# A change to a kernel

A Trainium2 kernel in raw Bass. Each change is traced through the code before it is run; then its result is given, and at the end why.

## The inputs

From the reference program:

~~~python
D_MODEL = 2048
BATCH = 1
SEQ = 256
DEPTH = 1
D_CONV = D_MODEL // 2
CONV_WIDTH = 3
N_HEADS = 16
N_KV_HEADS = 4
HEAD_DIM = 64
D_ATTN = N_HEADS * HEAD_DIM
D_KV = N_KV_HEADS * HEAD_DIM
WINDOW = 128
BLOCK = 128
ROPE_THETA = 10000.0
N_BRANCH = 2
D_FF = 5632
EPS = 1e-6
SPLIT_SIZES = (D_CONV, D_CONV, D_CONV, D_ATTN, D_KV, D_KV, D_MODEL, D_MODEL)
SPLIT_POINTS = tuple(int(p) for p in np.cumsum(SPLIT_SIZES)[:-1])
D_IN_PROJ = int(sum(SPLIT_SIZES))
D_MIX = D_MODEL
CONV_CH = D_MIX // 2
N_Q_HEADS = (D_MIX - CONV_CH) // HEAD_DIM
N_KV_HEADS_2 = 2
GQA_GROUP = N_Q_HEADS // N_KV_HEADS_2
ATTN_CH = N_Q_HEADS * HEAD_DIM
KV_CH = N_KV_HEADS_2 * HEAD_DIM
IN_COLS = 2 * CONV_CH + ATTN_CH + 2 * KV_CH
CONV_K = 31
ROT_DIM = HEAD_DIM // 4
ROPE_THETA_2 = 500000.0
N_KEYS = 128
N_EXPERTS = N_KEYS * N_KEYS
PEER_HEADS = 8
PEER_KEY_DIM = 256
PEER_HALF = PEER_KEY_DIM // 2
PEER_TOPK = 16
PEER_CHUNK = 128
_drawn_inputs = setup_inputs
def setup_inputs(seed=0):
    out = dict(first_inputs(seed))
    for name, value in second_inputs(seed + 1).items():
        if name != "x":
            out[name + "_2"] = value
    return out
def setup_inputs(seed=0):
    import zlib
    import numpy as np
    out = dict(_drawn_inputs(seed))
    spreads = {}
    factors = {'b_gate': 4.656,
     'sink_logits': 8.0,
     'norm1_g_2': 2.89,
     'conv_ln_g_2': 13.504,
     'conv_ln_b_2': 13.058,
     'q_norm_g_2': 7.602,
     'k_norm_g_2': 8.0,
     'attn_sinks_2': 164.902,
     'conv_dw_b_2': 6.001,
     'norm2_g_2': 5.788}
    for name, (base, spread) in spreads.items():
        noise = np.random.default_rng([zlib.crc32(name.encode()), seed]).standard_normal(out[name].shape)
        drawn = base * np.exp(spread * noise) if base else spread * noise
        out[name] = __import__('jax').numpy.asarray(drawn.astype(out[name].dtype))
    for name, factor in factors.items():
        out[name] = (out[name] * factor).astype(out[name].dtype)
    return out
~~~

## The kernel

This version passes the check below. Parts that the changes do not touch are left out, as marked.

~~~python
from contextlib import ExitStack
import numpy as np
import concourse.bass as bass
from concourse import mybir
F32 = mybir.dt.float32
F32R = mybir.dt.float32r
BF16 = mybir.dt.bfloat16
I32 = mybir.dt.int32
U32 = mybir.dt.uint32
ALU = mybir.AluOpType
ACT = mybir.ActivationFunctionType
AX = mybir.AxisListType
D = 2048
S = 256
EPS = 1e-6
# ... lines 16 to 26 left out
N_CONST = _columns(CONSTS, [("ident", 128), ("mean", 128), ("mask1", 512), ("mask2", 512), ("cos", 128),
                            ("sin", 128), ("invf", 8), ("iota", 128)])
N_PARAM = _columns(PARAMS, [("cw1", 24), ("fw", 264), ("fb", 88), ("bg", 32), ("b2", 16), ("cw2", 248), ("cb2", 8),
                            ("lng", 8), ("lnb", 8)])
def constants():
# ... lines 32 to 47 left out
    put("iota", np.tile(np.arange(128), (128, 1)))
    return c
class Engine:
# ... lines 51 to 63 left out
    def do(self, fn, *marks):
        self.wait(*marks)
        self.n += 1
        self.queue.append(lambda e: fn(e).then_inc(self.sem, 1))
        return (self.sem, self.n)
    def dma(self, fn, landing, *marks):
        self.wait(*marks)
        landing[1] += 16
        self.queue.append(lambda e: fn(e).then_inc(landing[0], 16))
# ... lines 73 to 80 left out
def _program(nc, a, out, ctx):
    def sem(name):
        return ctx.enter_context(nc.semaphore(name))
    PE, DV, AC, PO, SP = [Engine(sem("s_" + n)) for n in ("pe", "dve", "act", "pool", "sp")]
# ... lines 85 to 103 left out
    GB = at("GB", [128, D])
# ... lines 105 to 107 left out
    XX = at("XX", [128, 16, 2, S], F32R)
    XH, XL = XX[:, :, 0, :], XX[:, :, 1, :]
    STAGE = at("STAGE", [128, 16, S], offset=base[0])
    FH = at("FH", [128, 16, S], F32R)
    UF = at("UF", [128, 16, S], offset=base[0])
    FL = at("FL", [128, 16, S], F32R)
    arena = base[0]
    def over(name, shape, where, dt=F32):
        return at(name, shape, dt, offset=arena + where)
    K = 1024
    QT = over("QT", [128, 8, S], 0)
    KT = over("KT", [128, 4, S], 8 * K)
    V1 = over("V1", [128, 2, 256], 12 * K)
    GA = over("GA", [128, 16, S], 14 * K)
    GT = over("GT", [128, 4, S], 30 * K)
    AV = [over(f"AV{i}", [128, 4, S], 4 * K * i) for i in range(2)]
    GV = [over(f"GV{i}", [128, 4, S], 8 * K + 4 * K * i) for i in range(2)]
    GB1 = over("GB1", [128, D], 16 * K)
    JUNK = over("JUNK", [128, 2, 512], 34 * K)
    ZF = [over(f"ZF{i}", [128, 4, S], 24 * K + 4 * K * i) for i in range(2)]
    BF = over("BF", [128, 2, S], 32 * K)
    QT2 = QT
    KT2 = over("KT2", [128, 2, S], 8 * K)
    V2 = over("V2", [128, 2, 128], 10 * K)
    PT2 = over("PT2", [128, 2, 16, 128], 11 * K)
    Z2 = over("Z2", [128, 2, 1280], 11 * K)
    KD2 = over("KD2", [128, 2, 2, 128], 21 * K)
    HP = over("HP", [128, 8, 286], 27 * K)
    SG = over("SG", [128, 4, S], 36 * K)
    SUB = over("SUB", [128, 2, 16, 128], 0)
# ... lines 138 to 144 stand in the diff
          over("GM2", [128, 16, S], 16 * K)[:]]
    HB = over("HB", [128, 4, S], 32 * K)
    GOH = over("GOH", [128, 2, 4, 3, 32, 2], 36 * K, BF16)
    EQ = over("EQ", [128, 2, 4, 32, 2], 39 * K, BF16)
    OH2 = at("OH2", [128, 2, 4, 128, 2], BF16, offset=gb_at)
    TG = at("TG", [128, 128, 3, 2], BF16, offset=gb_at + 4 * K)
    TR = at("TR", [128, 2, S], offset=gb_at + 6 * K)
    mask1_at = const_at + 4 * CONSTS["mask1"][0]
    BP = at("BP", [128, 2, S], offset=const_at + 4 * CONSTS["mask2"][0])
    TAB = at("TAB", [128, 2, S], BF16, offset=mask1_at)
    KEYS2 = at("KEYS2", [128, 128, 2], BF16, offset=mask1_at + K)
    PS = ctx.enter_context(nc.psum_tensor("PS", [128, 4096], F32))
    def bank(i):
        return PS[:, 512 * i:512 * i + 512]
    def const(name):
        o, n = CONSTS[name]
        return CONST[:, o:o + n]
# ... lines 162 to 164 left out
    ident = const("ident")
# ... lines 166 to 169 left out
    l_ident, l_const, l_par, l_small, l_gb, l_gb1, l_bi, l_gb2, l_keys, l_out = [landing("l_" + n) for n in (
        "ident", "const", "par", "small", "gb", "gb1", "bi", "gb2", "keys", "out")]
# ... lines 172 to 207 left out
    for u0 in (4, 0):
        for g in range(4):
            units.extend((a["w_out_2"][g, u0 + u], 1024) for u in range(4))
# ... lines 211 to 213 left out
    for way, c in order:
# ... lines 215 to 220 left out
        for g in range(4):
            units.extend((a["peer_v"][g, 8 * c + u], 1024) for u in range(8))
    landed, hi_done, lo_done, mm_done = [], [], [], []
    def prepare(n):
        while len(hi_done) <= min(n, len(units) - 1):
            i = len(hi_done)
            while len(landed) <= min(i + NRAW - 1, len(units) - 1):
# ... lines 228 to 235 left out
            hi_done.append(AC.do(lambda e, raw=raw, hi=hi: e.activation(hi, raw, ACT.Copy), landed[i], used))
            lo_done.append(DV.do(lambda e, raw=raw, hi=hi, lo=lo: e.tensor_tensor(
                lo, raw, hi.bitcast(F32), ALU.subtract), hi_done[i], landed[i], used))
    background = []
    beside = []
    evacuations = []
    rate = [1]
    owed = [0]
    def advance(gens):
        while gens:
            try:
                next(gens[0])
                return
            except StopIteration:
                gens.pop(0)
    def step():
        advance(evacuations)
        advance(beside)
        owed[0] += rate[0]
        while owed[0] >= 1:
            owed[0] -= 1
            advance(background)
# ... lines 258 to 260 left out
    def together(*gens):
        gens = list(gens)
        while gens:
# ... lines 264 to 269 left out
    def settle():
        while evacuations:
            advance(evacuations)
    def flush():
        settle()
        while background or beside:
            advance(background)
            advance(beside)
    groups = [0]
    acc_free = [None, None]
    def product(by_token, nk, xh, xl, ready, k0=0, width=512):
        pair = groups[0] % 2
        groups[0] += 1
        banks = [bank(2 * pair), bank(2 * pair + 1)]
        for u in range(nk // 2):
            if u == 3:
                settle()
            i = len(mm_done)
            prepare(i + LOOK)
            hi = HI[:, i % NHI, 0:2 * width].rearrange("p (k n) -> p k n", k=2)
            lo = LO[:, i % NHI, 0:2 * width].rearrange("p (k n) -> p k n", k=2)
            first, last = u == 0, u == nk // 2 - 1
            def fn(e, u=u, hi=hi, lo=lo, first=first, last=last):
                if by_token:
                    for t in range(2):
                        o = banks[t][:, 0:width]
                        for k in range(2):
                            x, y = (z[:, k0 + 2 * u + k, 128 * t:128 * t + 128] for z in (xh, xl))
                            f, l = first and k == 0, last and k == 1
                            e.matmul(o, x, hi[:, k, :], start=f, stop=False, skip_group_check=True)
                            e.matmul(o, x, lo[:, k, :], start=False, stop=False, skip_group_check=True)
                            m = e.matmul(o, y, hi[:, k, :], start=False, stop=l, skip_group_check=True)
                    return m
                for c in range(width // 128):
                    o = banks[c // 2][:, 256 * (c % 2):256 * (c % 2) + 256]
                    for k in range(2):
                        x, y = (z[:, k0 + 2 * u + k, :] for z in (xh, xl))
                        h, w = (z[:, k, 128 * c:128 * c + 128] for z in (hi, lo))
                        f, l = first and k == 0 and c % 2 == 0, last and k == 1 and c % 2 == 1
                        e.matmul(o, h, x, start=f, stop=False, skip_group_check=True)
                        e.matmul(o, h, y, start=False, stop=False, skip_group_check=True)
                        m = e.matmul(o, w, x, start=False, stop=l, skip_group_check=True)
                return m
            mm_done.append(PE.do(fn, hi_done[i], lo_done[i], acc_free[pair] if first else None,
                                 ready(k0 + 2 * u + 1)))
            step()
        return pair, banks, mm_done[-1]
    sum_free = {}
    def product_both(ready, dst, rest, free):
        pair = groups[0] % 2
        groups[0] += 1
        halves = PS[:, 1024 * pair:1024 * pair + 1024].rearrange("p (c h s) -> p c h s", c=2, h=2)
        for u in range(4):
# ... lines 323 to 328 left out
            def fn(e, u=u, hi=hi, lo=lo):
                for c in range(2):
                    o = bank(2 * pair + c)
                    w = slice(128 * c, 128 * c + 128)
                    for k in range(4):
                        e.matmul(o, hi[:, k, w], XX[:, 4 * u + k, :, :].rearrange("p h s -> p (h s)"),
                                 start=u == 0 and k == 0, stop=False, skip_group_check=True)
                    for k in range(4):
                        m = e.matmul(o[:, 0:S], lo[:, k, w], XH[:, 4 * u + k, :], start=False, stop=u == 3 and k == 3,
                                     skip_group_check=True)
                return m
# ... lines 340 to 344 left out
        acc_free[pair] = sum_free[id(rest)] = m_sum = DV.do(lambda e: e.tensor_tensor(
            dst, halves[:, :, 0, :], rest[:], ALU.add), m, m_rest, free())
# ... lines 347 to 362 left out
    def rstd(ss, inv_n, v, y, m):
        m1 = DV.do(lambda e: e.tensor_scalar(v, ss, inv_n, EPS, ALU.mult, ALU.add), m)
# ... lines 365 to 381 left out
    def scale_of_both(m):
# ... lines 383 to 385 left out
        m1 = m = rstd(ss[:, 0:2], 1.0 / D, v, y1, m)
# ... lines 387 to 401 left out
    def normed(scale_and_mark, gb, m_g, free, m_id=None):
# ... lines 403 to 408 left out
        for q in range(4):
# ... lines 410 to 412 left out
            for t in range(2):
                i, b, fr = spare()
                def fn(e, q=q, t=t, b=b):
                    for j in range(4):
                        c = 128 * (4 * q + j)
                        m = e.transpose(b[:, 128 * j:128 * j + 128], UN[:, t, c:c + 128], ident)
                    return m
# ... lines 420 to 429 left out
    def split(dh, dl, src, *m):
        mh = AC.do(lambda e: e.activation(dh, src, ACT.Copy), *m)
        ml = DV.do(lambda e: e.tensor_tensor(dl, src, dh.bitcast(F32), ALU.subtract), mh, *m)
        return [mh, ml]
    def two(b):
        return b.rearrange("p (c s) -> p c s", c=2)
    def attention(nkv, q_tok, k_tok, v_tok, qt_, kt_, sc, pt, mask, sink, at0, m_in, res_box, on_pool):
        per = 8 // nkv
        m_q, m_k = [], []
        for t in range(2):
            for g in range(2):
                i, b, fr = spare()
                def fn(e, t=t, g=g, b=b):
                    for j in range(4):
                        c = 128 * (4 * g + j)
                        m = e.transpose(b[:, 128 * j:128 * j + 128], q_tok[:, t, c:c + 128], ident)
                    return m
# ... lines 447 to 453 left out
            def fn(e, t=t, b=b):
                for j in range(nkv):
                    m = e.transpose(b[:, 128 * j:128 * j + 128], k_tok[:, t, j, :], ident)
                return m
# ... lines 458 to 466 left out
        pt_read = [None, None]
# ... lines 468 to 470 left out
        def score(qt, g):
            mx = stats[qt][0]
            m_add = []
            for r in range(2):
                i, b, fr = spare()
                def fn(e, r=r, b=b):
                    for j in range(2):
                        h = 2 * g + j
                        m = e.matmul(b[:, 256 * j:256 * j + 256], qt_[64 * r:64 * r + 64, h, 128 * qt:128 * qt + 128],
                                     kt_[64 * r:64 * r + 64, h // per, :], start=True, stop=True,
                                     skip_group_check=True)
                    return m
# ... lines 483 to 509 left out
        def turn_over(qt, g):
            got = []
            for kb in range(2):
                i, b, fr = spare()
                def fn(e, kb=kb, b=b):
                    for j in range(4):
                        m = e.transpose(b[:, 128 * j:128 * j + 128], sc[:, 4 * g + j, 128 * kb:128 * kb + 128], ident)
                    return m
# ... lines 518 to 522 left out
                else:
                    t_free[i] = DV.do(lambda e, d=d, src=src: e.tensor_copy(d, src), m, pt_read[g // 2])
                got.append(t_free[i])
            m_t[g] = got
        def values(qt, half):
            i, b, fr = spare()
            def fn(e):
                for h0 in range(4 * half, 4 * half + 4, per):
                    kv = h0 // per
                    c = 128 * (h0 - 4 * half)
                    for r in range(2):
                        for kb in range(2):
                            rhs = pt[:, kb, 2 * h0:2 * h0 + 2 * per, :].rearrange("p (h r) s -> p r h s", r=2)[:, r]
                            m = e.matmul(b[64 * r:64 * r + 64, c:c + 128 * per], v_tok[:, kb, 64 * kv:64 * kv + 64],
                                         rhs, start=kb == 0, stop=kb == 1, skip_group_check=True)
                return m
            pt_read[half] = m = PE.do(fn, fr, m_t[2 * half], m_t[2 * half + 1])
            h, l = (z[:, at0 + 4 * half:at0 + 4 * half + 4, 128 * qt:128 * qt + 128] for z in (FH, FL))
            t_free[i] = sp = split(h, l, b.rearrange("p (k s) -> p k s", k=4), m, res_box.get("dst_free"))
# ... lines 542 to 572 left out
        res_box["pt_read"] = pt_read[1]
# ... lines 574 to 576 left out
    x_ready, m_un, m_un_read = normed(scale_of(1, m_ssq[0]), GB, m_gb, None, m_ident)
# ... lines 578 to 582 left out
    cosv, sinv = (const(n).rearrange("p (t c) -> p t c", t=2) for n in ("cos", "sin"))
    m_rope = []
    def rope(dst, src, t, nh, m):
        c = cosv[:, t, :].unsqueeze(1).to_broadcast([128, nh, 64])
        s = sinv[:, t, :].unsqueeze(1)
        w = turn[:, 0:64 * nh].rearrange("p (h d) -> p h d", d=64)
        before = m_rope[-1] if m_rope else None
        m1 = DV.do(lambda e: e.tensor_tensor(dst, src, c, ALU.mult), m, m_un_read, m_const)
        m2 = DV.do(lambda e: e.tensor_tensor(w[:, :, 0:32], src[:, :, 32:64],
                                             s[:, :, 0:32].to_broadcast([128, nh, 32]), ALU.mult), before)
        m3 = DV.do(lambda e: e.tensor_tensor(w[:, :, 32:64], src[:, :, 0:32],
                                             s[:, :, 32:64].to_broadcast([128, nh, 32]), ALU.mult), before)
        m_rope.append(DV.do(lambda e: e.tensor_tensor(dst, dst, w, ALU.add), m1, m2, m3))
        return m3, m_rope[-1]
    for g in range(2):
        pair, banks, m = product(True, 16, XH, XL, x_ready)
# ... lines 599 to 603 left out
        acc_free[pair] = free
    pair, banks, m = product(True, 16, XH, XL, x_ready)
    free = []
    for t in range(2):
        r, w = rope(k_tok[:, t, :, 0:64], banks[t][:, 0:256].rearrange("p (h d) -> p h d", d=64), t, 4, m)
        m_rope.append(DV.do(lambda e, t=t: e.tensor_copy(k_tok[:, t, :, 64:128], k_tok[:, t, :, 0:64]), w))
        free += [r, AC.do(lambda e, t=t, b=banks[t]: e.activation(V1[:, t, :], b[:, 256:512], ACT.Copy), m, r)]
    acc_free[pair] = free
# ... lines 612 to 614 left out
    background.append(attention(4, q_tok, k_tok, V1, QT, KT, sc1, pt1, const("mask1"), SINK[:, 0, :], 0,
                                [m_rope[-1], free], box1, False))
    CT = GB[:, 0:1024].rearrange("p (c s) -> p c s", c=4)
    PR = GB[:, 1024:2048].rearrange("p (c s) -> p c s", c=4)
    def taps(dst, src, w, c, m):
        ma = DV.do(lambda e: e.scalar_tensor_tensor(out=dst[:, 1:S], in0=src[:, 0:S - 1], scalar=par(w, 3 * c),
                                                    in1=dst[:, 1:S], op0=ALU.mult, op1=ALU.add), m)
        return DV.do(lambda e: e.scalar_tensor_tensor(out=dst[:, 0:S - 1], in0=src[:, 1:S], scalar=par(w, 3 * c + 2),
                                                      in1=dst[:, 0:S - 1], op0=ALU.mult, op1=ALU.add), ma)
    y_conv = []
    m_y = m_gb_read
    for half in range(2):
        pair, banks, m = product(False, 16, XH, XL, x_ready)
        acc_free[pair] = m_ct = [AC.do(lambda e, i=i, b=banks[i]: e.activation(CT[:, 2 * i:2 * i + 2, :], two(b),
                                                                              ACT.Copy), m, m_y) for i in range(2)]
        pair, banks, m = product(False, 16, XH, XL, x_ready)
        acc_free[pair] = m_pr = [DV.do(lambda e, i=i, b=banks[i]: e.tensor_tensor(
            PR[:, 2 * i:2 * i + 2, :], two(b), CT[:, 2 * i:2 * i + 2, :], ALU.mult), m, m_ct, m_y) for i in range(2)]
        m_cv = []
        for c in range(4):
            ct = 4 * half + c
            m1 = AC.do(lambda e, c=c, ct=ct: e.activation(CT[:, c, :], PR[:, c, :], ACT.Copy,
                                                          scale=par("cw1", 3 * ct + 1)), m_pr, m_par)
            m_cv.append(taps(CT[:, c, :], PR[:, c, :], "cw1", ct, m1))
        pair, banks, m = product(False, 16, XH, XL, x_ready)
        acc_free[pair] = m_b = [DV.do(lambda e, i=i, b=banks[i]: e.tensor_tensor(
            CT[:, 2 * i:2 * i + 2, :], two(b), CT[:, 2 * i:2 * i + 2, :], ALU.mult), m, m_cv) for i in range(2)]
        h, l = (z[:, 8 + 4 * half:12 + 4 * half, :] for z in (FH, FL))
        m_y = split(h, l, CT, m_b)
        y_conv.append(m_y)
    m_gb = SP.dma(lambda e: e.dma_start(GB[:], rows(a["norms"][1])), l_gb, m_y)
    def gate(dst, g, banks, m, off, *more):
        return [AC.do(lambda e, c=c: e.activation(dst[:, c, :], two(banks[c // 2])[:, c % 2, :], ACT.Sigmoid,
                                                  bias=par("bg", off + 4 * g + c)), m, m_par, *more)
                for c in range(4)]
    m_ga = []
    for g in range(4):
        pair, banks, m = product(False, 16, XH, XL, x_ready)
        acc_free[pair] = gate(GA[:, 4 * g:4 * g + 4, :], g, banks, m, 0)
        m_ga.append(acc_free[pair])
    m_ya = []
    for g in range(4):
        pair, banks, m = product(False, 8, FH, FL, lambda k: y_conv[(k - 8) // 4], k0=8)
        acc_free[pair] = [DV.do(lambda e, i=i, b=banks[i], d=GA[:, 4 * g + 2 * i:4 * g + 2 * i + 2, :]:
# ... lines 659 to 664 stand in the diff
        pair, banks, m = product(False, 16, XH, XL, x_ready)
        m_g = gate(GT[:], g, banks, m, 16, m_gt)
# ... lines 667 to 672 stand in the diff
        pair, banks, m = product(False, 8, FH, FL, lambda k: [box1[0], box1[1]])
        m_1 = [DV.do(lambda e, i=i, b=banks[i]: e.tensor_tensor(GT[:, 2 * i:2 * i + 2, :], two(b),
                                                                GT[:, 2 * i:2 * i + 2, :], ALU.mult), m, m_g)
               for i in range(2)]
        acc_free[pair] = m_1
# ... lines 678 to 687 stand in the diff
        marks = []
        if last and g == 3:
            root_table()
        for t in range(2):
            d = RES[:, t, 512 * g:512 * g + 512]
            r = DV.do(lambda e, d=d, b=banks[t]: e.tensor_tensor(d, b, d, ALU.add), m, *more)
            marks.append(r)
            if last:
                squares(d, t, g, UN[:, t, 512 * g:512 * g + 512], r, un_free)
        return marks
    m_junk = [None, None]
    def residual_both(banks, m, g, *more):
# ... lines 700 to 705 left out
        for t in range(2):
            r = DV.do(lambda e, t=t: e.tensor_tensor(UN[:, t, c], RES[:, t, c], GB[:, c], ALU.mult), marks[t], m_gb,
# ... lines 708 to 710 left out
    for g in range(4):
        pair, banks, m = product(True, 16, XH, XL, lambda k: mix_ready[k // 4])
        acc_free[pair] = residual(banks, m, g, True, m_x)
    m_x_read = mm_done[-1]
    x_ready, m_un, m_un_read = normed(scale_of(4, m_ssq[0]), GB, m_gb, m_x_read)
    m_gb = SP.dma(lambda e: e.dma_start(GB[:], rows(a["norms"][2])), l_gb, m_un)
    un_free.append(m_un_read)
    m_gb1 = SP.dma(lambda e: e.dma_start(GB1[:], rows(a["norms"][3])), l_gb1, mix_ready)
    def centred(dst, z, c0, ms, free, marks, then):
        for b in range(2):
            srcs = [(c, z[:, c, :]) for c in (2 * b, 2 * b + 1)]
            m = ms[b]
            for c, src in srcs:
                m1 = AC.do(lambda e, c=c, src=src: e.activation(dst[:, c, :], src, ACT.Identity,
                                                                bias=par("fb", c0 + c),
                                                                scale=par("fw", 3 * (c0 + c) + 1)), m, free)
            marks += [taps(dst[:, c, :], src, "fw", c0 + c, m1) for c, src in srcs]
# ... lines 728 to 737 left out
    def rotations():
        nonlocal m_sin, m_cos
        m = DV.do(lambda e: e.tensor_copy(SM[:, 14:16], POSI[:]), m_small)
        for t in range(2):
            m = DV.do(lambda e, t=t: e.tensor_scalar(rot[0][:, t, :], const("invf"), SM[:, 14 + t:15 + t], None,
                                                     ALU.mult), m, m_const)
        yield
        m = DV.do(lambda e: e.tensor_scalar(rot[1], rot[0], 1.0 / TWO_PI, None, ALU.mult), m)
        m = DV.do(lambda e: e.tensor_scalar(rot[1], rot[1], MAGIC, None, ALU.add), m)
        m = DV.do(lambda e: e.tensor_scalar(rot[1], rot[1], MAGIC, None, ALU.subtract), m)
        yield
        for c in (C1, C2, C3):
            m = DV.do(lambda e, c=c: e.scalar_tensor_tensor(out=rot[0], in0=rot[1], scalar=-c, in1=rot[0],
                                                            op0=ALU.mult, op1=ALU.add), m)
        yield
        m = DV.do(lambda e: e.tensor_scalar(rot[2], rot[0], float(np.pi / 2), None, ALU.add), m)
        m = DV.do(lambda e: e.tensor_scalar(rot[3], rot[2], float(np.pi), None, ALU.is_gt), m)
        m = DV.do(lambda e: e.scalar_tensor_tensor(out=rot[2], in0=rot[3], scalar=-TWO_PI, in1=rot[2],
                                                   op0=ALU.mult, op1=ALU.add), m)
        yield
        PI_ = 3.1415925
        m1 = DV.do(lambda e: e.tensor_scalar(rot[0], rot[0], PI_, -PI_, ALU.min, ALU.max), m)
        m2 = DV.do(lambda e: e.tensor_scalar(rot[2], rot[2], PI_, -PI_, ALU.min, ALU.max), m)
        m_sin = AC.do(lambda e: e.activation(rot[4], rot[0], ACT.Sin), m1)
        m_cos = AC.do(lambda e: e.activation(rot[5], rot[2], ACT.Sin), m2)
    background.append(rotations())
    ff_free = [mix_ready, mix_ready]
    zf_free = [mix_ready, mix_ready]
    sum_free[id(BF)] = mix_ready
    m_down = m_y_read
    n_ff = 0
    for n, th in enumerate(thirds):
        act_ready = []
        for q in th:
            av, gv = AV[n_ff % 2], GV[n_ff % 2]
            silu = []
            def first(m, av=av, silu=silu):
                silu.append(AC.do(lambda e: e.activation(av[:], av[:], ACT.Silu), m))
            def second(m, av=av, gv=gv, silu=silu, j=4 * (q - th[0]), i=n_ff % 2, act_ready=act_ready, m_down=m_down):
                m = DV.do(lambda e: e.tensor_tensor(gv[:], gv[:], av[:], ALU.mult), m, silu[0])
                ff_free[i] = split(FH[:, j:j + 4, :], FL[:, j:j + 4, :], gv[:], m, m_down)
                act_ready.append(ff_free[i])
            for i, (dst, c0, then) in enumerate(((av, 4 * q, first), (gv, 44 + 4 * q, second))):
                z, marks = ZF[i], []
                ms = [product_both(x_ready, z[:, 2 * b:2 * b + 2, :], BF, lambda i=i: zf_free[i]) for b in range(2)]
                zf_free[i] = marks
                evacuations.append(centred(dst, z, c0, ms, ff_free[n_ff % 2], marks, then))
            n_ff += 1
        for g in range(4):
            pair, banks, m = product(True, 4 * len(th), FH, FL, lambda k: act_ready[k // 4])
            if n == 2:
                acc_free[pair] = residual_both(banks, m, g, m_un)
            else:
                acc_free[pair] = residual(banks, m, g, False, m_un)
        if n == 0:
            m_gb1 = DV.do(lambda e: e.tensor_tensor(GB1[:], GB1[:], GB[:], ALU.mult), m_gb, m_gb1)
        m_down = mm_done[-1]
    m_x_read = m_down
    y1, m_y1, both = scale_of_both(m_ssq[0])
    x_ready, m_un, m_un_read = normed(both, GB1, m_gb1, m_x_read)
# ... lines 798 to 800 left out
    BI = UF[:].rearrange("p c s -> p (c s)")[:, 0:1280]
# ... lines 802 to 806 left out
    def causal(cs, m_h, taps):
        n = 0
        for c in cs:
            m_cv[c] = DV.do(lambda e, c=c: e.tensor_scalar(CV[:, c, :], HP[:, c, 0:S], par("cw2", 31 * c),
                                                           par("cb2", c), ALU.mult, ALU.add), m_h, m_pad, m_res)
        yield
        for k in range(1, 31):
            for c in cs:
                m_cv[c] = DV.do(lambda e, c=c, k=k: e.scalar_tensor_tensor(
                    out=CV[:, c, :], in0=HP[:, c, k:k + S], scalar=par("cw2", 31 * c + k), in1=CV[:, c, :],
                    op0=ALU.mult, op1=ALU.add), m_cv[c])
# ... lines 818 to 820 left out
    DG = STAGE[:].rearrange("p c s -> p (c s)")[:, 0:2048].rearrange("p (i j) -> p i j", j=128)
# ... lines 822 to 846 left out
        pair, banks, m = product(False, 16, XH, XL, x_ready)
        acc_free[pair] = m_sg = [AC.do(lambda e, c=c, banks=banks: e.activation(
            SG[:, c, :], two(banks[c // 2])[:, c % 2, :], ACT.Sigmoid, bias=par("b2", 8 + 4 * half + c)), m, m_h,
            arena_free) for c in range(4)]
        pair, banks, m = product(False, 16, XH, XL, x_ready)
        acc_free[pair] = m_h = [DV.do(lambda e, c=c, banks=banks: e.scalar_tensor_tensor(
            out=HP[:, 4 * half + c, 30:286], in0=two(banks[c // 2])[:, c % 2, :], scalar=par("b2", 4 * half + c),
            in1=SG[:, c, :], op0=ALU.add, op1=ALU.mult), m, m_sg) for c in range(4)]
# ... lines 855 to 858 left out
    for g in range(3):
        w = 512 if g < 2 else 256
        pair, banks, m = product(True, 16, XH, XL, x_ready, width=w)
        free = []
        for t in range(2):
            d = Z2[:, t, 512 * g:512 * g + w]
            r = DV.do(lambda e, d=d, g=g, w=w, b=banks[t]: e.tensor_tensor(
                d, b[:, 0:w], BI[:, 512 * g:512 * g + w], ALU.add), m, m_bi, arena_free)
            free.append(r)
            z_done[t].append(r)
        acc_free[pair] = free
    m_bi_read = free
    m_qk = []
    def heads_normed(t):
# ... lines 873 to 875 left out
        m = AC.do(lambda e: e.activation(sq, Z2[:, t, 0:1152], ACT.Square), z_done[t], m_un_read)
        m_qk.append(AC.do(lambda e: e.activation(V2[:, t, :], Z2[:, t, 1152:1280], ACT.Copy), z_done[t]))
        yield
        m = DV.do(lambda e: e.tensor_reduce(ss, sq.rearrange("p (h d) -> p h d", d=64), AX.X, ALU.add), m)
# ... lines 880 to 882 left out
        m = DV.do(lambda e: e.tensor_tensor(z, z, y.unsqueeze(2).to_broadcast([128, 18, 64]), ALU.mult), m)
        yield
        m = [DV.do(lambda e, i=i, lo=lo, n=n: e.tensor_tensor(
            z[:, lo:lo + n, :], z[:, lo:lo + n, :], QKG[:, i, :].unsqueeze(1).to_broadcast([128, n, 64]), ALU.mult),
# ... lines 887 to 889 left out
        c, s = (w[:, t, :].unsqueeze(1).to_broadcast([128, 18, 8]) for w in (cos2, sin2))
        w4 = [un[:, 2048 * t + 1200 + 144 * i:2048 * t + 1344 + 144 * i].rearrange("p (h d) -> p h d", d=8)
              for i in range(4)]
        ms = [DV.do(lambda e, o=o, r=r, f=f: e.tensor_tensor(o, r, f, ALU.mult), m, m_sin, m_cos)
              for o, r, f in ((w4[0], r1, c), (w4[1], r2, s), (w4[2], r2, c), (w4[3], r1, s))]
        yield
        m1 = DV.do(lambda e: e.tensor_tensor(r1, w4[0], w4[1], ALU.subtract), ms)
        m2 = DV.do(lambda e: e.tensor_tensor(r2, w4[2], w4[3], ALU.add), ms)
        kz = Z2[:, t, 1024:1152].rearrange("p (k d) -> p k d", k=2)
        m3 = [DV.do(lambda e, j=j: e.tensor_copy(KD2[:, t, :, 64 * j:64 * j + 64], kz), m1, m2) for j in range(2)]
        m_qk.extend([m1, m2, m3])
        yield
    box2 = {"sc_free": m_qk, "dst_free": m_down}
    sc2 = UN[:].rearrange("p t (h k) -> p (t h) k", k=256)
    beside.insert(0, together(heads_normed(0), heads_normed(1)))
    background.append(pause(8))
    background.append(attention(2, Z2[:, :, 0:1024], KD2, V2, QT2, KT2, sc2, PT2, const("mask2"), SINK[:, 1, :], 8,
                                m_qk, box2, False))
    m_h = conv_input(1, m_h)
    m_x_read = mm_done[-1]
    beside.append(causal([4, 5], m_h, 3))
    on_pe = [causal_pe(c, m_h) for c in (6, 7)]
    rate[0] = 2
    while on_pe or 1 not in box2:
        step()
        advance(on_pe)
    while beside:
        advance(beside)
    box1["pt_read"] = box2["sc_free"]
    un_free.append(box2["sc_free"])
    rate[0] = 1
    conv_ready = []
    def layer_normed():
        nonlocal m_gb, m_keys
        i, b, fr = spare()
        held.add(i)
        mu = b[:, 0:S]
        HV = HP[:].rearrange("p c s -> p (c s)")[:, 0:2048].rearrange("p (c s) -> p c s", c=8)
        def summed(o, src, c, m):
            return PE.do(lambda e: e.matmul(o, const("mean"), src[:, c, :], start=c == 0, stop=c == 7,
# ... lines 930 to 936 left out
        held.add(i2)
        var = b[:, 0:S]
        quarters, m_sq = [], []
        for q in range(4):
            c2 = slice(2 * q, 2 * q + 2)
            quarters.append(DV.do(lambda e, c2=c2: e.tensor_tensor(
                CV[:, c2, :], CV[:, c2, :], mu.unsqueeze(1).to_broadcast([128, 2, S]), ALU.subtract), m))
            m_sq.append(AC.do(lambda e, c2=c2: e.activation(HV[:, c2, :], CV[:, c2, :], ACT.Square), quarters[q],
# ... lines 945 to 960 left out
        for half in range(2):
            c4 = slice(4 * half, 4 * half + 4)
            m = DV.do(lambda e, c4=c4: e.tensor_tensor(CV[:, c4, :], CV[:, c4, :], yy.unsqueeze(1).to_broadcast(
                [128, 4, S]), ALU.mult), m_yy)
            ms = [AC.do(lambda e, c=c: e.activation(HV[:, c, :], CV[:, c, :], ACT.Silu, bias=par("lnb", c),
# ... lines 966 to 968 left out
            conv_ready.append(split(FH[:, 4 * half:4 * half + 4, :], FL[:, 4 * half:4 * half + 4, :],
# ... lines 970 to 972 left out
        m_keys = PO.dma(lambda e: e.dma_start(KEYT[:], a["keys"]), l_keys, box2["pt_read"], ms)
    m_keys = None
    background.append(layer_normed())
    for g in range(4):
        pair, banks, m = product(True, 8, FH, FL, lambda k: [box2[0], box2[1]], k0=8)
        acc_free[pair] = residual(banks, m, g, False, m_res)
    flush()
    for g in range(4):
        pair, banks, m = product(True, 8, FH, FL, lambda k: conv_ready[k // 4])
        acc_free[pair] = residual(banks, m, g, True, m_res)
    x_ready, m_un, m_un_read = normed(scale_of(4, m_ssq[0]), GB, m_gb, m_x_read)
# ... lines 984 to 986 left out
        m = DV.do(lambda e: e.max(v[:, 0:8], s), m)
        ma = DV.do(lambda e: e.max_index(idx[:, 0:8], v[:, 0:8], s), m)
        m = DV.do(lambda e: e.match_replace(s, v[:, 0:8], s, NEG), m, ma)
        m = DV.do(lambda e: e.max(v[:, 8:16], s), m)
        return DV.do(lambda e: e.max_index(idx[:, 8:16], v[:, 8:16], s), m, ma)
    last_choice = [None]
    def choose(t, g):
        T = TK[:, t, :]
        dd = T[:, 32 * g:32 * g + 32].rearrange("p (h k) -> p h k", k=16)
        halves = [T[:, 128 * p + 32 * g:128 * p + 32 * g + 32] for p in (1, 2)]
# ... lines 997 to 1011 stand in the diff
            cand = CAND[:, h]
            m_c = DV.do(lambda e, h=h, cand=cand: e.tensor_tensor(
                cand, v16[:, 32 * h:32 * h + 16].unsqueeze(2).to_broadcast(sh),
                v16[:, 32 * h + 16:32 * h + 32].unsqueeze(1).to_broadcast(sh), ALU.add), m_i)
            ms.append(best(vals[:, 16 * h:16 * h + 16], cidx[:, 16 * h:16 * h + 16],
                           cand.rearrange("p i k -> p (i k)"), m_c))
            yield
        v2 = vals.rearrange("p (h k) -> p h k", k=16)
        m1 = DV.do(lambda e: e.tensor_tensor(dd, v2, v2[:, :, 0:1].to_broadcast([128, 2, 16]), ALU.subtract), ms)
# ... lines 1021 to 1034 stand in the diff
        m_x2 = m1
        m1 = DV.do(lambda e: e.tensor_reduce(sm, dd, AX.X, ALU.add), m_e)
        m1 = DV.do(lambda e: e.reciprocal(sm, sm), m1)
        m_gate = DV.do(lambda e: e.tensor_tensor(dd, dd, sm.unsqueeze(2).to_broadcast([128, 2, 16]), ALU.mult), m1)
        last_choice[0] = [m_x2, m_gate]
        if g == 3:
# ... lines 1041 to 1056 stand in the diff
                return m
            m = PE.do(fn, fr, m_qh, m_keys)
            qh_free[g % 2] = m
            d = SUB[:, t, 4 * g:4 * g + 4, :]
# ... lines 1061 to 1070 stand in the diff
        for t in range(2):
            i, b, fr = spare()
            def fn(e, t=t, b=b):
                for j in range(3):
                    m = e.transpose(b[:, 128 * j:128 * j + 128], TK[:, t, 128 * j:128 * j + 128], ident)
                return m
            turned.append((i, b, PE.do(fn, fr, chosen)))
        read = [m for _, _, m in turned]
        m_tab.append(DV.do(lambda e: e.tensor_copy(KEYS2[:], const("iota").unsqueeze(2).to_broadcast([128, 128, 2])),
                           read))
        def two_each(v):
            return v.rearrange("p (q j) -> p q j", j=2)
        for t, (i, b, _) in enumerate(turned):
            c = slice(128 * t, 128 * t + 128)
            tg = [TG[:, 64 * t:64 * t + 64, n, :] for n in range(3)]
            m1 = DV.do(lambda e, b=b, c=c: e.tensor_copy(TAB[:, 0:2, c], b[:, 128:384].rearrange(
# ... lines 1087 to 1094 left out
            t_free[i] = [m1, m3]
            m_tab.extend([m1, m6])
# ... lines 1097 to 1100 left out
    gm_ready = [None] * 8
    oh_read = [None, None]
    def gates(r, spread):
        marks = []
        built = [None, None]
        def build(blk):
            k, ts, qs = blk % 2, slice(8 * blk, 8 * blk + 8), slice(4 * blk, 4 * blk + 4)
            def pairs(i, n):
                return TAB[:, i, ts].rearrange("p (q j) -> p q j", j=2).unsqueeze(2).to_broadcast([128, 4, n, 2])
            m_oh = DV.do(lambda e: e.tensor_tensor(
                OH2[:, k], KEYS2[:].unsqueeze(1).to_broadcast([128, 4, 128, 2]), pairs(1, 128), ALU.is_equal),
                m_tab, oh_read[k])
            m = DV.do(lambda e: e.tensor_tensor(
                EQ[:, k], KEYS2[:, 32 * r:32 * r + 32, :].unsqueeze(1).to_broadcast([128, 4, 32, 2]), pairs(0, 32),
                ALU.is_equal), m_tab, oh_read[k])
            built[k] = [m_oh, DV.do(lambda e: e.tensor_tensor(
                GOH[:, k], EQ[:, k].unsqueeze(2).to_broadcast([128, 4, 3, 32, 2]),
                TG[:, qs].unsqueeze(3).to_broadcast([128, 4, 3, 32, 2]), ALU.mult), m)]
        def accumulated(k, b, fr):
            def fn(e):
                for j in range(8):
                    o = b[:, 256 * k + 32 * j:256 * k + 32 * j + 32]
                    for i in range(3):
                        m = e.matmul(o, OH2[:, k, j // 2, :, j % 2], GOH[:, k, j // 2, i, :, j % 2], start=i == 0,
                                     stop=i == 2, skip_group_check=True)
                return m
            return PE.do(fn, built[k], fr)
        def side_by_side(k, b, fr):
            def fn(e):
                for j in range(8):
                    o = b[:, 128 * j:128 * j + 96].rearrange("p (i s) -> p i s", i=3)
                    m = e.matmul(o, OH2[:, k, j // 2, :, j % 2], GOH[:, k, j // 2, :, :, j % 2], start=True,
# ... lines 1133 to 1139 stand in the diff
            k = blk % 2
            if blk < 31:
                build(blk + 1)
            for _ in range(spread if blk % 4 else max(spread - 1, 1)):
                yield
            if apart:
                i, b, fr = spare_two()
                m_pe = oh_read[k] = side_by_side(k, b, fr)
                src = b.rearrange("p (j x) -> p j x", x=128)[:, :, 0:96].rearrange("p j (i s) -> p s j i", i=3)
                for c in range(2):
                    slot = place(2 * r + c)
                    marks = DV.do(lambda e, c=c, slot=slot, src=src, blk=blk: e.tensor_reduce(
                        GM[slot][:, :, 8 * blk:8 * blk + 8], src[:, 16 * c:16 * c + 16], AX.X, ALU.add), m_pe,
# ... lines 1153 to 1158 left out
            if k:
                src = b.rearrange("p (t k) -> p k t", k=32)
                for c in range(2):
                    slot = place(2 * r + c)
                    t_free[i] = AC.do(lambda e, c=c, slot=slot, src=src, blk=blk: e.activation(
                        GM[slot][:, :, 8 * blk - 8:8 * blk + 8], src[:, 16 * c:16 * c + 16, :], ACT.Copy), m_pe,
                        gm_read[slot])
                marks = t_free[i]
        gm_ready[2 * r] = gm_ready[2 * r + 1] = marks
    hb_free = None
    def weighted(c, j, m, src, dst, free):
        assert gm_ready[c] is not None
        gm = GM[place(c)][:, 4 * j:4 * j + 4, :]
        m = DV.do(lambda e: e.tensor_tensor(dst, src, gm, ALU.mult), m, gm_ready[c])
        gm_read[place(c)].append(m)
        return split(FH[:, 4 * j:4 * j + 4, :], FL[:, 4 * j:4 * j + 4, :], dst, m, free[2 * j], free[2 * j + 1])
    def gelu(d, m):
        return AC.do(lambda e: e.activation(d, d, ACT.Gelu), m)
    def hidden(c, j, ms, free, act_ready):
        nonlocal hb_free
        m1 = [gelu(HB[:, 2 * i:2 * i + 2, :], ms[i]) for i in range(2)]
        yield
        hb_free = weighted(c, j, m1, HB[:], HB[:], free)
        act_ready.append(hb_free)
    def up(c, free, act_ready):
        for j in range(4):
            ms = [product_both(x_ready, HB[:, 2 * i:2 * i + 2, :], BP, lambda: hb_free) for i in range(2)]
            evacuations.append(hidden(c, j, ms, free, act_ready))
    def up_staged(dst, staged, free):
        for j in range(4):
            pair, banks, m = product(False, 16, XH, XL, x_ready)
            acc_free[pair] = m1 = [AC.do(lambda e, i=i, j=j, b=banks[i]: e.activation(
                dst[:, 4 * j + 2 * i:4 * j + 2 * i + 2, :], two(b), ACT.Gelu), m, free) for i in range(2)]
            staged.append(m1)
    def down(c, act_ready, then=None):
        for g in range(4):
            pair, banks, m = product(True, 16, FH, FL, lambda k: act_ready[k // 4])
            if g == 3 and then is not None:
                then(mm_done[-8:])
            acc_free[pair] = m_r = residual(banks, m, g, False, m_un)
            if c == 7:
                m_st = SP.dma(lambda e, g=g: e.dma_start(
                    out.rearrange("(t p) d -> p t d", p=128)[:, :, 512 * g:512 * g + 512],
                    RES[:, :, 512 * g:512 * g + 512]), l_out, m_r)
        return m_st if c == 7 else mm_done[-8:]
    def first_gates():
        nonlocal hb_free
        gm_read[1] = list(chosen)
        yield from pause(3)
# ... lines 1208 to 1230 stand in the diff
                                                              blocks(GM[place(2)], j), ALU.mult), m_moved[j],
                               gm_ready[2])
            gm_read[place(2)].append(m_third[j])
            yield
    def split_into(ready, src, marks):
        def then(free):
            for j in range(4):
                ready.append(split(blocks(FH, j), blocks(FL, j), blocks(src, j), marks[j], free[2 * j + 1]))
        return then
    rate[0] = 1
    down(1, ready[1], split_into(ready[0], GM[2], m_first))
    gm_read[2].extend(ready[0])
    rate[0] = 1.4
    background.extend([gates(1, 1), multiply_third()])
    down(0, ready[0], split_into(ready[2], GM[0], m_third))
    gm_read[0].extend(ready[2])
    rate[0] = 1
    for c in range(2, 8):
        if c > 2:
            up(c, free, ready[c])
        if c in (2, 4):
            background.append(gates(c // 2 + 1, 3))
        free = down(c, ready[c])
# ... lines 1254 to 1263 left out
    def _(e):
        AC.run(e)
# ... lines 1266 to 1323 left out
~~~

## The check

Each version is built for the chip and then run in the instruction-level simulator with its race detector on. The run must end, and the outputs must be finite and agree with the reference within bounds. A version can fail by a data race, a semaphore race, a deadlock, NaN or inf, wrong values, a read of memory that it has not written, or a refusal by the build. The simulator fills memory that was never written with NaN and refuses most reads of bytes that still belong to an earlier tile.

## Change 1, to the kernel above

~~~diff
--- before.py
+++ after.py
@@ -138,7 +138,7 @@
     KEYT = over("KEYT", [128, 16, 128], 16 * K)
     QH = [over(f"QH{i}", [128, 4, S], 24 * K + 4 * K * i) for i in range(2)]
     CAND = GB[:].rearrange("p (h i k) -> p h i k", i=16, k=16)
-    CANE = over("CANE", [128, 2, 16, 16], 32 * K)
+    CANE = over("CANE", [128, 16, 16, 2], 32 * K, BF16)
     assert arena + 40 * K <= 229344, arena
     TK = over("TK", [128, 3, 384], 34 * K)
     GM = [UN[:].rearrange("p t (k s) -> p (t k) s", s=S), over("GM1", [128, 16, S], 0)[:],
@@ -659,6 +659,11 @@
                                 e.tensor_tensor(d, two(b), d, ALU.mult), m, m_ga[g]) for i in range(2)]
         m_ya.append(acc_free[pair])
     mix_ready = [None] * 4
+    def mixed(js, m_read):
+        for j in js:
+            mix_ready[j] = split(XH[:, 4 * j:4 * j + 4, :], XL[:, 4 * j:4 * j + 4, :], GA[:, 4 * j:4 * j + 4, :],
+                                 m_read, m_yb[j])
+            yield
     m_yb = []
     m_gt = None
     for g in range(4):
@@ -667,6 +672,7 @@
         acc_free[pair] = m_g
         if g == 3:
             m_x_read = m
+            evacuations.append(mixed(range(0, 3), m))
         if g == 0:
             flush()
             m_x = SP.dma(lambda e: e.dma_start(RES[:], xin), l_x, box1["sc_free"])
@@ -678,10 +684,7 @@
         d = GA[:, 4 * g:4 * g + 4, :]
         m_gt = DV.do(lambda e, d=d: e.tensor_tensor(d, d, GT[:], ALU.add), m_1, m_ya[g])
         m_yb.append(m_gt)
-        if g == 3:
-            for j in range(4):
-                mix_ready[j] = split(XH[:, 4 * j:4 * j + 4, :], XL[:, 4 * j:4 * j + 4, :],
-                                     GA[:, 4 * j:4 * j + 4, :], m_x_read, m_yb[j])
+    advance([mixed(range(3, 4), m_x_read)])
     m_y_read = mm_done[-1]
     un_free = [box1["pt_read"]]
     def residual(banks, m, g, last, *more):
@@ -997,15 +1000,19 @@
         W = TK[:, 2, :]
         v16, i16, f16 = W[:, 0:64], W[:, 64:128].bitcast(U32), W[:, 128:192]
         vals, cidx, sel = W[:, 192:224], W[:, 224:256].bitcast(U32), W[:, 256:288].bitcast(U32)
-        self_, sm = W[:, 288:320], W[:, 352:354]
-        f4 = f16.rearrange("p (h s k) -> p h s k", s=2, k=16)
+        which, sm = W[:, 288:304].bitcast(BF16), W[:, 352:354]
+        first16 = W[:, 320:336].bitcast(BF16).rearrange("p (m j) -> p m j", j=2)
+        twice = f16.bitcast(BF16).rearrange("p (x j) -> p x j", j=2)
+        f5 = twice.rearrange("p (h s k) j -> p h s k j", s=2, k=16)
         before = last_choice[0]
         m_i = []
         for i in range(4):
             m_i.append(best(v16[:, 16 * i:16 * i + 16], i16[:, 16 * i:16 * i + 16], SUB[:, t, 4 * g + i, :],
                             [m_sub[t][g], before, m_un]))
             yield
-        m = DV.do(lambda e: e.tensor_copy(f16, i16), m_i)
+        m = [DV.do(lambda e: e.tensor_copy(twice, i16.unsqueeze(2).to_broadcast([128, 64, 2])), m_i),
+             DV.do(lambda e: e.tensor_copy(first16, const("iota")[:, 0:16].unsqueeze(2).to_broadcast([128, 16, 2])),
+                   m_i)]
         sh = [128, 16, 16]
         ms = []
         for h in range(2):
@@ -1021,14 +1028,18 @@
         m_dd = m1
         for p, (op, n) in enumerate(((ALU.logical_shift_right, 4), (ALU.bitwise_and, 15))):
             m1 = DV.do(lambda e, op=op, n=n: e.tensor_scalar(sel, cidx, n, None, op), ms, m1)
-            m1 = DV.do(lambda e: e.tensor_copy(self_, sel), m1)
-            w = self_.unsqueeze(2).to_broadcast([128, 32, 16])
-            io = const("iota")[:, 0:16].unsqueeze(1).to_broadcast([128, 32, 16])
-            c3 = CANE[:].rearrange("p h k m -> p (h k) m")
-            m1 = DV.do(lambda e, w=w, io=io, c3=c3: e.tensor_tensor(c3, io, w, ALU.is_equal), m1)
-            m1 = DV.do(lambda e, p=p: e.tensor_tensor(CANE[:], CANE[:], f4[:, :, p, :].unsqueeze(2).to_broadcast(
-                [128, 2, 16, 16]), ALU.mult), m1, m)
-            m1 = DV.do(lambda e, p=p, c3=c3: e.tensor_reduce(halves[p], c3, AX.X, ALU.add), m1)
+            m1 = DV.do(lambda e: e.tensor_copy(which, sel), m1)
+            c4 = CANE[:]
+            m1 = DV.do(lambda e, c4=c4: e.tensor_tensor(
+                c4, first16.unsqueeze(1).to_broadcast([128, 16, 16, 2]),
+                which.rearrange("p (q j) -> p q j", j=2).unsqueeze(2).to_broadcast([128, 16, 16, 2]), ALU.is_equal),
+                m1, m)
+            c5 = c4.rearrange("p (h q) m j -> p h q m j", h=2)
+            m1 = [DV.do(lambda e, p=p, c5=c5, h=h: e.tensor_tensor(
+                c5[:, h], c5[:, h], f5[:, h, p].unsqueeze(1).to_broadcast([128, 8, 16, 2]), ALU.mult), m1)
+                for h in range(2)]
+            m1 = DV.do(lambda e, p=p, c4=c4: e.tensor_reduce(
+                halves[p].rearrange("p (q j) -> p q j", j=2), c4.rearrange("p q m j -> p q j m"), AX.X, ALU.add), m1)
             yield
             if p == 0:
                 m_e = AC.do(lambda e: e.activation(dd, dd, ACT.Exp), m_dd)
@@ -1041,16 +1052,11 @@
             chosen[t] = [m_x2, m_gate]
     m_sub = [[], []]
     qh_free = [None, None]
-    rate[0] = 0.9
-    for g in range(4):
-        pair, banks, m = product(False, 16, XH, XL, x_ready)
-        qh = QH[g % 2]
-        acc_free[pair] = m_qh = [AC.do(lambda e, i=i, qh=qh, b=banks[i]: e.activation(
-            qh[:, 2 * i:2 * i + 2, :], two(b), ACT.Copy), m, qh_free[g % 2], box2["pt_read"], conv_ready)
-            for i in range(2)]
+    m_keys_read = []
+    def against_keys(g, qh, m_qh):
         for t in range(2):
             i, b, fr = spare()
-            def fn(e, g=g, t=t, b=b, qh=qh):
+            def fn(e, t=t, b=b):
                 for j in range(4):
                     m = e.matmul(b[:, 128 * j:128 * j + 128], qh[:, j, 128 * t:128 * t + 128], KEYT[:, 4 * g + j, :],
                                  start=True, stop=True, skip_group_check=True)
@@ -1061,10 +1067,17 @@
             t_free[i] = AC.do(lambda e, b=b, d=d: e.activation(d, b.rearrange("p (k s) -> p k s", k=4), ACT.Copy), m,
                               conv_ready, box2["pt_read"], box2[1])
             m_sub[t].append(t_free[i])
-        if g < 3:
-            background.extend(choose(t, g) for t in range(2))
-    m_keys_read = m
-    background.extend(choose(t, 3) for t in range(2))
+        m_keys_read.append(m)
+        yield
+    rate[0] = 0.9
+    for g in range(4):
+        pair, banks, m = product(False, 16, XH, XL, x_ready)
+        qh = QH[g % 2]
+        acc_free[pair] = m_qh = [AC.do(lambda e, i=i, qh=qh, b=banks[i]: e.activation(
+            qh[:, 2 * i:2 * i + 2, :], two(b), ACT.Copy), m, qh_free[g % 2], box2["pt_read"], conv_ready)
+            for i in range(2)]
+        evacuations.append(against_keys(g, qh, m_qh))
+        background.extend(choose(t, g) for t in range(2))
     m_tab = []
     def tables():
         turned = []
@@ -1133,7 +1146,7 @@
                                  stop=True, skip_group_check=True)
                 return m
             return PE.do(fn, built[k], fr)
-        apart = r != 1
+        apart = r > 1
         build(0)
         yield
         for blk in range(32):
@@ -1208,23 +1221,29 @@
         hb_free = tables()
         rate[0] = 1.15
         yield from gates(0, 1)
+    def blocks(a, j):
+        return a[:, 4 * j:4 * j + 4, :]
+    m_first, m_third, m_moved = [None] * 4, [None] * 4, [None] * 4
+    def first_blocks():
+        nonlocal hb_free
+        for j in range(4):
+            while len(staged[2]) <= j:
+                yield
+            m_first[j] = DV.do(lambda e: e.tensor_tensor(blocks(GM[2], j), blocks(GM[2], j), blocks(GM[0], j),
+                                                         ALU.mult), staged[0][j], gm_ready[0])
+            m_moved[j] = AC.do(lambda e: e.activation(blocks(GM[0], j), blocks(UF, j), ACT.Copy), m_first[j],
+                               staged[2][j])
+            yield
+            hb_free = weighted(1, j, [staged[1][j], hb_free], blocks(STAGE, j), HB[:], [m_moved[j]] * 8)
+            ready[1].append(hb_free)
+            yield
     ready = [[] for _ in range(8)]
     staged = [[] for _ in range(3)]
-    background.append(first_gates())
+    background.extend([first_gates(), first_blocks()])
     up_staged(GM[2], staged[0], m_keys_read)
     up_staged(STAGE[:], staged[1], None)
     up_staged(UF[:], staged[2], None)
     flush()
-    def blocks(a, j):
-        return a[:, 4 * j:4 * j + 4, :]
-    m_first, m_third, m_moved = [None] * 4, [None] * 4, [None] * 4
-    for j in range(4):
-        m_first[j] = DV.do(lambda e, j=j: e.tensor_tensor(blocks(GM[2], j), blocks(GM[2], j), blocks(GM[0], j),
-                                                          ALU.mult), staged[0][j], gm_ready[0])
-        m_moved[j] = AC.do(lambda e, j=j: e.activation(blocks(GM[0], j), blocks(UF, j), ACT.Copy), m_first[j],
-                           staged[2][j])
-        hb_free = weighted(1, j, [staged[1][j], hb_free], blocks(STAGE, j), HB[:], [m_moved[j]] * 8)
-        ready[1].append(hb_free)
     def multiply_third():
         for j in range(4):
             m_third[j] = DV.do(lambda e, j=j: e.tensor_tensor(blocks(GM[0], j), blocks(GM[0], j),
~~~

### Trace

1. The diff, hunk by hunk.
 - `CANE`: float32 [128,2,16,16] becomes bf16 [128,16,16,2] at arena 32K, 2048 bytes to 1024.
 - `mixed`: splits GA into XH/XL for blocks 0 to 2, as an evacuation during the last g; block 3 is split after the loop.
 - `choose`: `which`, `first16`, `twice` as bf16 views of TK[:, 2]; two copies, then new compare, multiply and reduce.
 - `against_keys`: the key matmuls move into an evacuation; `m_keys_read` becomes a list.
 - `apart = r > 1`: gates(0) now accumulates in PSUM and evacuates on ScalarE.
 - `first_blocks`: the loop filling `m_first`, `m_moved` and `ready[1]` becomes a background generator.

2. `mixed`. Is `mix_ready` filled before use? It is appended at g == 3, after the gate product. In the following 8-wide product u runs 0 to 3. Steps at u = 0, 1, 2 emit j = 0, 1, 2, and `if u == 3: settle()` drains the rest. `m_yb[0..2]` exist by then. `advance([mixed(range(3, 4), m_x_read)])` runs j = 3 to its yield after `m_yb.append`. Writes to XH/XL wait on `m_read`, the last matmul reading the old XX; the product running meanwhile reads FH/FL. The arguments of `split` are function parameters, so each call keeps its own j. Closed.

3. `choose` columns of W: v16 0:64, i16 64:128, f16 128:192, vals 192:224, cidx 224:256, sel 256:288, which 288:304, first16 320:336, sm 352:354. None overlap. `which` holds 32 bf16, `first16` 16x2, `twice` 64x2. Both copies wait on `m_i`, whose inputs waited on `before`, so the preceding choice has finished with them. The compare waits on `m1, m`, so both are written first.

4. `choose` indices. c4[q,m,j] compares m with `which[2q+j]`. Choice 2q+j belongs to head q // 8, matching `(h q)` with h=2. The multiplier `f5[:, h, p]` is [16,2], a value per m repeated over j. Reducing `p q j m` over m gives [128,16,2], the order of `halves[p]`. Numbers up to 127 are exact in bf16, and the reduction writes the float32 TK. Operands have at most three free dimensions. Closed for values and legality.

5. `against_keys`. Can `choose(t, g)` index `m_sub[t][g]` too early? `step()` advances evacuations before background, and the first step after the append runs the generator whole up to its yield. For g = 3 that is u = 0 of the first `up_staged` product. `m_keys_read` is passed as a list and is flattened only in `AC.do` after that product, when four marks are present. QH[g % 2] is reused two groups later, after `qh_free` was set. Inside, `g` and `qh` are parameters and t and b are defaults. Closed.

6. `apart = r > 1`. With r = 0 `accumulated` issues three adjacent matmuls per j with start on i = 0. A later start clears bits in the bank, but per the Trainium skill's PSUM page it clears bits and not data, and each group is finished first. ScalarE now writes GM[0], which is UN. It waits on `m_pe`, a PE count later than the transposes of UN and, through `built`, later than all choices reading SUB. The spare-bank lines 1153 to 1158 are left out; printed code shows no other user of `spare` while gates(0) runs. Nothing wrong found.

7. `first_blocks` ordering. `advance` only touches `gens[0]`, so it starts after `first_gates` ends; `gm_ready[0]` and `hb_free` are set. `while len(staged[2]) <= j: yield` ends, because `flush()` follows the third `up_staged`, when four entries exist. No hang.

8. `first_blocks` closures. The removed code wrote `lambda e, j=j: e.tensor_tensor(blocks(GM[2], j), ...` and `lambda e, j=j: e.activation(blocks(GM[0], j), ...`. The new lines are `m_first[j] = DV.do(lambda e: e.tensor_tensor(blocks(GM[2], j), ...` and `m_moved[j] = AC.do(lambda e: e.activation(blocks(GM[0], j), blocks(UF, j), ACT.Copy), ...`. When is j read? `do` only performs `self.queue.append(lambda e: fn(e).then_inc(self.sem, 1))`, and the queues are played by `AC.run(e)` at the end of the file. The generator is long exhausted then, and its j is 3.

9. By hand. Trip 0 is emitted meaning block 0 but acts on GM[2][12:16] and GM[0][12:16]. Trips 1 and 2 do the same, and trip 3 is the only intended one. So GM[2] blocks 0 to 2 stay bare Gelu values with no gate. Block 3 is multiplied by the gate, then by contents moved from UF block 3 on later trips. GM[0] blocks 0 to 2 keep chunk 0's gates instead of the third activations.

10. Consumers. `split_into(ready[0], GM[2], m_first)` passes `blocks(src, j)` as an argument, so it takes the real blocks: ungated hidden values for 12 of the 16 key rows of chunk 0 enter `down(0)`. `multiply_third` has `j=j` and multiplies gates of chunk 0 by gates of chunk 2. `weighted` has j as a parameter and stays right. A dense sum over 1536 experts replaces a sparse gated one, and chunk 2 loses its activations, so the output is far off.

11. Does a race come first? m_first of trip 1 reads GM[0] block 3, written by m_moved of trip 0. Between them `weighted(1, 0, ...)` puts a VectorE split that waits on ScalarE's `mh` and on `m_moved[0]`, so the order holds. GM[2] block 3 was written by `staged[0][3]`, and `gm_ready[0]` is a ScalarE mark from the end of gates(0), at the tail of background work; ScalarE is strict FIFO. The read of UF block 3 in early trips waits on `m_first[j]` and `staged[2][j]`, not on `staged[2][3]`. Both are on ScalarE: if emitted first it reads old FL bytes, which were written; if gates(0) ends after `staged[2][3]`, its mark covers the write. A narrow emission window between remains, where a same-engine read lacks its own wait. That is possible, not certain.

12. NaN? Every block touched has been written with finite data, and products of Gelu values and gates stay moderate.

13. Weighing: the late-bound j is certain on every schedule and leaves finite wrong data in chunks 0 and 2. The possible ScalarE race in step 11 ranks behind it. The forecast is wrong values.

Verdict before the run: it gives wrong values (chance of passing: 3 in 100).

### Result

The version read memory that it had not written, or went out of bounds.

~~~text
RuntimeError: Attempt to read data for sbuf tensor UF_65 (id: 22) accessed memory that's potentially conflicting with
  - FL_66 (line 92, 
~~~

## Trying a fix

Step 8 found it. `UF_65` (id 22) is `m_moved`'s late-bound read of UF block 3; `FL_66` still owned those bytes, the refusal step 11 discounted. Line 92 follows FL's name, likely its allocation; the message is cut there. Both lambdas need `j=j`.

~~~diff
--- before.py
+++ after.py
@@ -1230,7 +1230,7 @@
             while len(staged[2]) <= j:
                 yield
-            m_first[j] = DV.do(lambda e: e.tensor_tensor(blocks(GM[2], j), blocks(GM[2], j), blocks(GM[0], j),
+            m_first[j] = DV.do(lambda e, j=j: e.tensor_tensor(blocks(GM[2], j), blocks(GM[2], j), blocks(GM[0], j),
                                                          ALU.mult), staged[0][j], gm_ready[0])
-            m_moved[j] = AC.do(lambda e: e.activation(blocks(GM[0], j), blocks(UF, j), ACT.Copy), m_first[j],
+            m_moved[j] = AC.do(lambda e, j=j: e.activation(blocks(GM[0], j), blocks(UF, j), ACT.Copy), m_first[j],
                                staged[2][j])
             yield
~~~

Each copy now reads the UF block that `staged[2][j]` covers, and the split into FL block j waits on `m_moved[j]`. Later UF blocks are written beside earlier FL blocks, on disjoint bytes. No storage or semaphore count changes. A second fault could still hide in the bf16 choice or in the ScalarE evacuation of `gates(0)`, whose bank handling is partly left out; both traced clean, so a pass is likely. Chance of passing: 87 in 100.

The patched version passed the check.

The run confirms that binding j at creation removes the refusal and leaves outputs within bounds; the patched version was not run on a chip. The patch cures the fault, adds no wait and keeps every part of the change, including the generator's overlap with `up_staged`. The two changed lines ran together, so neither is proven alone. That line 92 is an allocation was a guess at left-out lines.

## Why change 1 failed

The deciding rule is in the stated check: most reads of bytes that still belong to an earlier tile are refused, even when they hold finite data. Before the change the loop stood after `flush()` and all three `up_staged` calls, and both lambdas carried `j=j`. The second binding removes the refused read; the first only gives the products their own blocks. A chip would be harmed: by the code, wrong blocks are multiplied and moved, without an error.

The trace in hindsight. Steps 8 and 9 found the late-bound `j`, but step 11 lost the outcome: "if emitted first it reads old FL bytes, which were written". It assumed that written bytes are readable under any name.

Step 11 also left open whether a move is queued ahead of the Gelu of block 3. The yields were never counted against the steps: once `first_gates` has ended, trip 0 is allowed as soon as the first of the four products of the third `up_staged` is done, and the remaining three take 24 steps. Some of the yields before it are in left-out lines, but the refusal shows that `first_gates` ended in time. ScalarE is strict FIFO, so a move queued ahead of the Gelu of block 3 runs ahead of it and is a stale read.

Step 13 then ranked wrong values first, though the refused read stops the run before any output is compared. The wrong values of step 10 would follow on a chip, which was not run.

To carry over. When an instruction is queued as a lambda that runs later, in a loop or in a generator, check that each variable it reads that changes afterwards is bound at creation. Where a late binding reaches a block of an aliased buffer, count the emission order to see which name last wrote those bytes.
